# A change to a kernel

A Trainium2 kernel in raw Bass. Each change is traced through the code before it is run; then its result is given, and at the end why.

## The inputs

From the reference program:

~~~python
D_MODEL = 1024
BATCH = 1
SEQ = 512
DEPTH = 1
CHUNK = 64
N_LEFT_CHUNKS = 8
BAND = (N_LEFT_CHUNKS + 1) * CHUNK
A_HEADS = 8
A_HEAD_DIM = 64
A_WIDTH = A_HEADS * A_HEAD_DIM
REL_CLIP = 256
B_HEADS = 8
B_HEAD_DIM = 64
B_WIDTH = B_HEADS * B_HEAD_DIM
IDX_HEADS = 8
IDX_DIM = 32
TOPK_MAX = 256
Q_BLOCK = 128
ROPE_THETA = 500000.0
ROT_DIM_B = B_HEAD_DIM // 4
ROT_DIM_IDX = IDX_DIM // 4
EPS = 1e-6
NEG = -1e30
SPLIT_SIZES = (
    A_WIDTH, A_WIDTH, A_WIDTH, A_WIDTH,
    B_WIDTH, B_HEAD_DIM, B_HEAD_DIM, B_WIDTH,
    IDX_HEADS * IDX_DIM, IDX_DIM, IDX_HEADS,
    D_MODEL, D_MODEL,
)
IN_WIDTH = sum(SPLIT_SIZES)
DEPTH_2 = 2
N_MIXERS = 2
N_A_LAYERS = (DEPTH_2 + 1) // 2
N_B_LAYERS = DEPTH_2 // 2
HG_HEADS = 6
HG_KDIM = 128
HG_VDIM = 128
HG_CHUNK = 64
HG_F = HG_HEADS * HG_KDIM
HG_V = HG_HEADS * HG_VDIM
MLA_HEADS = 6
MLA_Q_LORA = 384
MLA_KV_LORA = 256
MLA_NOPE = 128
MLA_ROPE = 64
MLA_QK = MLA_NOPE + MLA_ROPE
MLA_VDIM = 128
ROPE_THETA_2 = 10000.0
MIX_W = 768
def setup_inputs(seed=0):
    out = dict(first_inputs(seed))
    for name, value in second_inputs(seed + 1).items():
        if name != "x":
            out[name + "_2"] = value
    return out
def setup_inputs(seed=0):
    import zlib
    import numpy as np
    out = dict(_drawn_inputs(seed))
    spreads = {}
    factors = {'norm_gain': 3.452,
     'b_merge': 8.0,
     'rel_bias': 5.569,
     'mix_norm_g_2': 3.402,
     'ffn_norm_g_2': 2.84,
     'mem_norm_g_2': 8.0,
     'mem_q_norm_g_2': 8.0,
     'mem_k_norm_g_2': 8.0,
     'conv_b_2': 2.913,
     'hg_lb_logits_2': 2.902,
     'hg_out_norm_g_2': 4.622,
     'mla_qa_norm_g_2': 8.0,
     'mla_kva_norm_g_2': 8.0,
     'mla_q_norm_g_2': 8.0,
     'mla_k_norm_g_2': 8.0}
    for name, (base, spread) in spreads.items():
        noise = np.random.default_rng([zlib.crc32(name.encode()), seed]).standard_normal(out[name].shape)
        drawn = base * np.exp(spread * noise) if base else spread * noise
        out[name] = __import__('jax').numpy.asarray(drawn.astype(out[name].dtype))
    for name, factor in factors.items():
        out[name] = (out[name] * factor).astype(out[name].dtype)
    return out
~~~

## The kernel

This version passes the check below. Parts that the changes do not touch are left out, as marked.

~~~python
from contextlib import ExitStack
import numpy as np
import concourse.bass as bass
from concourse import mybir
F32 = mybir.dt.float32
F32R = mybir.dt.float32r
I32 = mybir.dt.int32
I8 = mybir.dt.int8
ALU = mybir.AluOpType
ACT = mybir.ActivationFunctionType
P = 128
TOK = 512
NT = TOK // P
D = 1024
KD = D // P
# ... lines 16 to 21 left out
DH = 64
NHEAD = 8
IDXH = 8
IDXD = 32
MEM = 256
# ... lines 27 to 44 left out
        self.slabs, self.banks, self.kts, self.empties = slabs, banks, kts, empties
        self.done = slabs[-1] + 1
def plan_stream():
    jobs, emptied, n, u = {}, [], 0, 0
    count = {"act": 0, "dve": 0}
    def add(name, nslab, nbank, kts, who):
        nonlocal n, u
        jobs[name] = Job(list(range(n, n + nslab)), list(range(u, u + nbank)), kts, who)
        n += nslab
        u += nbank
# ... lines 55 to 62 stand in the diff
    for k in range(4):
        add(f"ka{k}", 1, 1, KD, "act")
    add("va", 4, NT, KD, "act")
# ... lines 66 to 111 left out
    for k in range(2):
        add(f"uv{k}", 1, NT, 2, "act")
    ffn(1)
# ... lines 115 to 121 stand in the diff
    for group, names, parts, m, nt in (("mk", [f"mk{l}{k}" for l in range(2) for k in range(2)], 1, 2, MEM // P),
                                       ("qm0", ["qm00", "qm01"], 1, 2, NT), ("ho", [f"ho{h}" for h in range(HG)], 1, 1, NT),
                                       ("cq", ["cq"], 3, 1, NT), ("ckv", ["ckv"], 2, 1, NT),
                                       ("qm1", ["qm10", "qm11"], 1, 2, NT), ("qn", [f"qn{h}" for h in range(MLH)], 2, 1, NT),
                                       ("kn", [f"kn{h}" for h in range(MLH)], 1, 1, NT)):
        groups[group] = (len(groups), names, m, nt)
# ... lines 128 to 134 left out
HEADS, GROUPS = plan_heads()
# ... lines 136 to 141 left out
def build(nc, stream, xt_in, memt_in, pars, convp, consts, rope_tabs, toep, masks8, resets, cz_in, pos_in, out):
    with ExitStack() as ctx:
        BASE = 16512
        KB = 1024
        def at(name, shape, kb, dt=F32):
            return nc.alloc_sbuf_tensor_at(name, shape, dt, offset=BASE + int(kb * KB))
        def bank(name):
            return ctx.enter_context(nc.psum_tensor(name, [P, TOK], F32))
        def sem(name):
            return ctx.enter_context(nc.semaphore(name))
# ... lines 152 to 157 left out
        CONST = at("CONST", [P, 7, P], 80)
        IDENT, ONES, BONES, ROTB, ROTI, ROTM, CHB = (CONST[:, i, :] for i in range(7))
# ... lines 160 to 164 left out
        PB = at("PB", [P, 3, TOK], 94)
        PT = at("PT", [P, 2, TOK], 100)
        SQ = at("SQ", [P, 2, TOK], 104)
        RS = at("RS", [P, TOK], 108)
        TMP = at("TMP", [P, 2, TOK], 110)
# ... lines 170 to 188 left out
        VB = at("VB", [P, NT, DH], A0 + 64)
        IW = at("IW", [P, NT, IDXH], A0 + 65)
# ... lines 191 to 199 left out
        MKT = [at(f"MKT{l}", [P, 2, MEM], A0 + 84 + 4 * l) for l in range(2)]
# ... lines 201 to 204 left out
        HB = at("HB", [P, HG, TOK], A0 + 16)
# ... lines 206 to 215 left out
        RESET = at("RESET", [P, TOK], A0 + 82)
# ... lines 217 to 238 left out
        DB = [bank(f"DB{i}") for i in range(4)]
        SC = [bank(f"SC{i}") for i in range(2)]
        TB = bank("TB")
        OB = bank("OB")
        RB = [TB, OB]
        RH = [RS, SB[:, 1, :]]
# ... lines 245 to 258 left out
        act_emptied = sem("act_emptied")
# ... lines 260 to 267 left out
        sq_done = sem("sq_done")
        ss_done = sem("ss_done")
        std_done = sem("std_done")
        rs_ready = sem("rs_ready")
        rs_spread = sem("rs_spread")
# ... lines 273 to 278 stand in the diff
        x_new = sem("x_new")
        rot_done = sem("rot_done")
# ... lines 281 to 291 left out
        o_out = sem("o_out")
# ... lines 293 to 296 left out
        hs_done = sem("hs_done")
# ... lines 298 to 317 left out
        arena_free = sem("arena_free")
        gain_done = sem("gain_done")
        cv_g = sem("cv_g")
# ... lines 321 to 326 stand in the diff
                    for e in range(2):
                        r = slice(DH * e, DH * e + DH)
                        w = P * (i + 1)
                        h = 2 * p + e
# ... lines 331 to 337 stand in the diff
                for i in range(NT):
                    for e in range(2):
                        r = slice(DH * e, DH * e + DH)
                        w = P * (i + 1)
                        off = {1: 0, 2: 256, 3: 640}.get(i, 0)
# ... lines 343 to 349 stand in the diff
            for p in range(2):
                for i in range(NT):
                    for e in range(2):
                        r = slice(DH * e, DH * e + DH)
                        h = 2 * p + e
# ... lines 355 to 361 stand in the diff
                r = slice(DH * (h % 2), DH * (h % 2) + DH)
                for i in range(NT):
                    w = P * (i + 1)
                    yield dict(qk=[(QN[:, h, P * i:P * i + P], KN[:, h, 0:w]),
# ... lines 366 to 372 stand in the diff
                         ("l", list(steps_l())), ("m1", list(steps_m(1)))):
            for s in it:
# ... lines 375 to 380 stand in the diff
        def _(sp):
            for j in range(RING):
                sp.dma_start(RAW[:, j, :], stream[j]).then_inc(raw_in[j], 16)
            with sp.Fori(1, NSLAB // RING) as it:
                for j in range(RING):
                    sp.wait_ge(lo_done, it * RING + (j - RING + 1))
                    sp.dma_start(RAW[:, j, :], stream[bass.ds(it * RING + j, 1)].rearrange("o p n -> (o p) n")
                                 ).then_inc(raw_in[j], 16)
            for m in range(KD):
                sp.wait_ge(dve_emptied, EMPTIED[JOBS[f"dn1{m}"].banks[0]][1])
# ... lines 391 to 393 left out
        def _(pool):
            def low(j, n):
                s = j % SPLIT
                pool.wait_ge(hi_done, n + 1)
                nc.gpsimd.tensor_tensor(WL[:, s, :], RAW[:, j, :], WH[:, s, :].bitcast(F32),
                                        ALU.subtract).then_inc(lo_done, 1)
# ... lines 400 to 436 left out
        def _(pe):
# ... lines 438 to 442 left out
            def feature_job(*args, **kw):
                for _ in feature_tiles(*args, **kw):
                    pass
# ... lines 446 to 463 left out
            def packed_job(name, operands):
# ... lines 465 to 468 left out
                for a, (hi, lo) in enumerate(operands):
                    wait_empty(job.banks[a])
# ... lines 471 to 478 left out
            def token_job(name, hi, lo, n, tiles=NT, xready=None):
                job = JOBS[name]
                per = job.kts // len(job.slabs)
                for j, sl in enumerate(job.slabs):
                    pe.wait_ge(lo_done, sl + 1)
                    s = sl % SPLIT
                    for kk in range(per):
                        k = j * per + kk
                        if xready is not None:
                            pe.wait_ge(xl_done, xready + k + 1)
                        for t in range(tiles):
                            if k == 0:
                                wait_empty(job.banks[t])
                            o = DB[job.banks[t] % 4][:, 0:n]
                            c, ts = slice(n * kk, n * kk + n), slice(P * t, P * t + P)
                            mm(o, hi(k)[:, ts], WH[:, s, c], start=(k == 0), stop=False)
                            mm(o, lo(k)[:, ts], WH[:, s, c], start=False, stop=False)
                            last = mm(o, hi(k)[:, ts], WL[:, s, c], start=False, stop=(k == job.kts - 1))
                    last.then_inc(slab_used, 1)
            def xh(k):
                return XH[:, k, :]
            def xl(k):
                return XL[:, k, :]
            def sum_cols(o, sq, mat, start=True, stop=True):
                m, nt = mat.shape[-1], sq.shape[-1] // P
                for t in range(nt):
                    last = mm(o[:, m * t:m * t + m], sq[:, P * t:P * t + P], mat, start=start and t == 0,
                              stop=stop and t == nt - 1)
                return last
            def spread(o, src):
                for t in range(src.shape[-1] // P):
# ... lines 510 to 526 stand in the diff
                        next(beside, None)
                    if k < n:
                        s = seg[k]
                        if s["g"] >= 2:
                            pe.wait_ge(bm_done, s["g"] - 1)
                        for a, (l, r) in enumerate(s["qk"]):
                            last = mm(SC[s["g"] % 2][:, 0:s["w"]], l, r, start=(a == 0), stop=(a == len(s["qk"]) - 1))
                        last.then_inc(qk_done, 1)
                    if 2 <= k < n + 2:
                        s = seg[k - 2]
                        if tb_read is not None and k == 2:
                            pe.wait_ge(*tb_read)
                        pe.wait_ge(nrm_done, s["g"] + 1)
                        if s["g"]:
                            pe.wait_ge(pt_done, s["g"])
                        for t in range(s["w"] // P):
                            last = nc.tensor.transpose(TB[:, P * t:P * t + P], PB[:, s["g"] % 3, P * t:P * t + P], IDENT)
                        last.then_inc(tr_done, 1)
# ... lines 545 to 552 stand in the diff
                        last.then_inc(pv_done, 1)
            def rotate(r, mat, src, ready):
                pe.wait_ge(*ready)
                if r >= 2:
                    pe.wait_ge(roped, r - 1 if r < 8 else r)
                mm(RB[r % 2 if r < 8 else 0][:, :], mat, src, start=True, stop=True).then_inc(rot_done, 1)
            def emptied(name):
                return act_emptied, EMPTIED[JOBS[name].banks[-1]][1]
            def head_sum(group, a, part=0):
                q0, names, m, nt = GROUPS[group]
                bank_, c0 = SUMS_AT[group]
                idxs = HEADS[names[a]][1]
                c = c0 + m * nt * a
                o, idx = bank_[:, c:c + m * nt], idxs[part]
                mat = BONES[:, 0:P:DH] if m == 2 else ONES[:, 0:1]
                sq = (TMP[:, a % 2, :] if group in ("qm0", "ho") else square_at(idx))[:, 0:P * nt]
                pe.wait_ge(hs_sq, idx + 1)
                if group == "kn":
                    if a == 0:
                        pe.wait_ge(kpe_sq, 1)
                    sum_cols(o, sq, mat, a == 0, False)
                    sum_cols(o, PB[:, 2, :], BONES[:, 0:1], False, a == MLH - 1).then_inc(hs_ss, 1)
                    return
                many = group == "qn"
                if many and part == 1:
                    mat = BONES[:, DH * (a % 2):DH * (a % 2) + 1]
                last = sum_cols(o, sq, mat, part == 0 and (a == 0 or not many),
                                part == len(idxs) - 1 and (a == MLH - 1 or not many))
                if not (many and part == 1 and a % 2 == 0):
                    last.then_inc(hs_ss, 1)
            def head_spread(name, bank_=None):
                q = HEADS[name][0]
                pe.wait_ge(hs_bc, q + 1)
                if q >= 2 and name[:2] != "ho":
                    pe.wait_ge(hs_done, q - 1)
                group = name[:2] if name[:2] in GROUPS else name[:3] if name[:3] in GROUPS else name
                n = P * GROUPS[group][3]
                src = HB[:, int(name[2]), :] if group == "ho" else (RS, RESET)[q % 2] if group == "qm0" else RH[q % 2]
                spread(bank_ if bank_ is not None else (SC[1], OB)[q % 2], src[:, 0:n]).then_inc(hs_rb, 1)
# ... lines 592 to 601 stand in the diff
            rotate(2, ROTI, IK[:, :], emptied("ik"))
            rotate(3, ROTB, KBT[:, :], emptied("kb"))
            feature_job("qa1", xh, xl)
# ... lines 605 to 618 left out
            for g in ("qb", "ga", "gb"):
                for k in range(4):
                    feature_job(f"{g}{k}", xh, xl)
            for k in range(KD):
                feature_job(f"za{k}", xh, xl)
                if k >= 4:
                    rotate(k, ROTB, QB[:, k - 4, :], emptied(f"qb{k - 4}"))
# ... lines 626 to 632 stand in the diff
                packed_job(f"pab{k}", [(lambda j: YAH[:, j, :], lambda j: YAL[:, j, :]),
                                       (lambda j: YBH[:, j, :], lambda j: YBL[:, j, :])])
            pe.drain().then_inc(arena_free, 1)
            pe.wait_ge(zb_used, KD)
            for k in range(KD):
                feature_job(f"o1_{k}", lambda j: MH[:, j, :], lambda j: ML[:, j, :])
# ... lines 639 to 645 left out
            for l in range(2):
                for k in range(2):
                    feature_job(f"mk{l}{k}", lambda j: XH[:, j, MEM * l:MEM * l + MEM],
                                lambda j: XL[:, j, MEM * l:MEM * l + MEM], n=MEM, xready=XLB[1] + KD * l)
# ... lines 650 to 666 stand in the diff
                token_job(f"hv{k}", xh, xl, 384)
            fill = ["qm00", "qm01"] + [f"hg{k}" for k in range(HG)]
            n = 0
            pe.wait_ge(*emptied("hv1"))
            for h in range(HG):
                for l in range(10):
# ... lines 673 to 676 left out
                    if h == HG - 1 and l in (4, 5):
                        pe.wait_ge(*emptied("hg4"))
# ... lines 679 to 698 left out
                    if l == 0:
                        beside = [feature_tiles(fill.pop(0), xh, xl) for _ in range(2 if h < 2 else 1)]
# ... lines 701 to 831 left out
            pe.wait_ge(hs_done, HEADS["kn5"][0] + 1)
            pe.wait_ge(*emptied("uv1"))
            attention(segments["l"])
            attention(segments["m1"])
            pe.wait_ge(o_out, 18)
            tail(1, lambda j: YH1[:, j, :], lambda j: YL1[:, j, :], 6)
        @block.scalar
        def _(act):
            A = nc.scalar.activation
            split_next = [0]
            def high(n, turn=0, turns=0):
# ... lines 843 to 845 left out
                A(WH[:, n % SPLIT, :], RAW[:, n % RING, :], ACT.Copy).then_inc(hi_done, 1)
# ... lines 847 to 850 left out
            def job_ready(name):
                split_past(name)
                act.wait_ge(slab_used, JOBS[name].done)
            def evac(name, dst, func=ACT.Copy, t=0, width=TOK, **kw):
# ... lines 855 to 867 stand in the diff
                for l, base in halves:
                    for k in range(KD):
                        if ni == 1 and k % 4 == 3:
                            split_past(f"o1_{2 + 2 * l + k // 4}")
                        act.wait_ge(xt_done, base + k + 1)
                        A(XH[:, k, n * l:n * l + n], TMP[:, k % 2, 0:n], ACT.Copy).then_inc(xh_done, 1)
            def head_square(idx, src, n=TOK):
                if idx >= QN0 + 4:
                    act.wait_ge(hs_ss, idx - 3)
                elif idx >= QN0:
                    act.wait_ge(hs_ss, QN0)
                elif idx >= 2:
                    act.wait_ge(hs_ss, idx - 1)
                A(square_at(idx)[:, 0:n], src, ACT.Square).then_inc(hs_sq, 1)
            def group_std(group, scale, eps):
                g, names, m, nt = GROUPS[group]
                act.wait_ge(hs_ss, HEADS[names[-1]][1][-1] + 1)
                if g >= 2:
                    act.wait_ge(hs_bc, HEADS[list(GROUPS.values())[g - 1][1][0]][0])
                bank_, c = SUMS_AT[group]
                n = m * nt * len(names)
                A(HR[:, g % 2, 0:n, 0], bank_[:, c:c + n], ACT.Sqrt, scale=scale,
                  bias=col("eps", eps)).then_inc(hs_std, len(names))
            def attention(seg, after=None):
                n = len(seg)
                for k in range(n + 2):
                    if k >= 2:
                        s = seg[k - 2]
                        g = s["g"]
                        act.wait_ge(tr_done, g + 1)
                        if g >= 2:
                            act.wait_ge(pv_done, g - 1)
                        A(PT[:, g % 2, 0:s["w"]], TB[:, 0:s["w"]], ACT.Copy).then_inc(pt_done, 1)
                    if k < n:
                        s = seg[k]
                        g = s["g"]
                        act.wait_ge(bm_done, g + 1)
                        if g >= 3:
                            act.wait_ge(tr_done, g - 2)
                        A(PB[:, g % 3, 0:s["w"]], SB[:, g % 2, 0:s["w"]], ACT.Exp, scale=-1.0,
                          bias=ST[:, g % 4:g % 4 + 1], accum_out=ST[:, 8 + g % 4:9 + g % 4]).then_inc(exp_done, 1)
                        if after is not None:
                            after(s)
# ... lines 911 to 922 left out
            A(LBC[:, 0:18], LBC[:, 0:18], ACT.Exp).then_inc(lb_e, 1)
            act.wait_ge(x_in, 16 * KD)
# ... lines 925 to 935 stand in the diff
            evac("qa0", QA[:, 0, :], scale=DH ** -0.5)
            evac("qa1", QA[:, 1, :], scale=DH ** -0.5)
            n = 0
            for i in range(1, NT):
                w = P * (i + 1)
                for h in range(IDXH):
# ... lines 942 to 944 left out
                    A(SB[:, n % 2, 0:w], SC[n % 2][:, 0:w], ACT.Relu).then_inc(irelu_done, 1)
# ... lines 946 to 963 left out
            def next_bias(s):
                if s["kind"] == "a" and s["last"] and s["grp"] < 2:
                    act.dma_start(TP[:, s["grp"], :, :], toep[s["grp"] + 2]).then_inc(toep_in[s["grp"]], 16)
# ... lines 967 to 972 left out
            act.wait_ge(arena_free, 1)
# ... lines 974 to 980 left out
            norm(1, lambda k: MRAW[:, k, :], lambda k: None, MEM, ((0, XTB[1]), (1, XTB[1] + KD)))
            split_past(f"o1_{KD - 1}")
            norm(2, None, None, halves=())
            for l in range(2):
                for k in range(2):
# ... lines 986 to 999 stand in the diff
                A(HK[:, k, :], b[:, :], ACT.Sigmoid, scale=-1.0).then_inc(act_emptied, 1)
            for k in range(HG):
                evac(f"hq{k}", HQ[:, k, :], ACT.Silu)
            act.wait_ge(lb_done, 1)
            for k in range(HG):
                act.wait_ge(act_emptied, EMPTIED[JOBS[f"hf{k}"].banks[0]][1])
                A(HB[:, k, :], HB[:, k, :], ACT.Ln, scale=LBC[:, 30 + k:31 + k], bias=LBC[:, 24 + k:25 + k]).then_inc(hf_ln, 1)
# ... lines 1007 to 1010 left out
            def head_out(h):
                act.wait_ge(ho_mm, h + 1)
                A(HQ[:, h, :], OB[:, :], ACT.Copy).then_inc(ho_out, 1)
                act.wait_ge(ho_out, h + 1)
                square(h + 2, HQ[:, h, :])
            def square(use, src):
                if use >= 2:
                    act.wait_ge(hs_ss, sq0 + use - 1)
                A(TMP[:, use % 2, :], src, ACT.Square).then_inc(hs_sq, 1)
            for h in range(HG):
                for l in range(7):
                    act.wait_ge(lv_e, 8 * h + l + 1)
                    A(SB[:, l % 2, :], SB[:, l % 2, :], ACT.Exp).then_inc(lv_x, 1)
# ... lines 1024 to 1026 left out
                A(SQ[:, h % 2, :], HB[:, h, :], ACT.Exp).then_inc(lv_x, 1)
                A(SB[:, 1, :], SB[:, 1, :], ACT.Exp).then_inc(lv_x, 1)
                if h == 0:
                    for k in range(2):
                        evac(f"qm0{k}", QM[:, k, :])
                    act.wait_ge(act_emptied, EMPTIED[JOBS["qm01"].banks[0]][1])
# ... lines 1033 to 1096 left out
            def evacuated(name, t=0):
                act.wait_ge(act_emptied, EMPTIED[JOBS[name].banks[t]][1])
# ... lines 1099 to 1108 left out
            A(PB[:, 2, :], KPE[:, :], ACT.Square).then_inc(kpe_sq, 1)
# ... lines 1110 to 1131 left out
        def _(dve):
            V = nc.vector
            chain = [0]
            def link(ins):
# ... lines 1136 to 1141 stand in the diff
                V.tensor_copy(RS[:, 0:n].rearrange("p (t n) -> p t n", n=P), NR[:, 0:nt, :].broadcast_to([P, nt, P])
# ... lines 1143 to 1150 stand in the diff
                    if a < len(srcs):
                        src, gain, _ = srcs[a]
                        if base + a >= 2:
                            dve.wait_ge(xl_done, base + a - 1)
                        V.scalar_tensor_tensor(TMP[:, a % 2, 0:n], src, gain, SC[1][:, 0:n], ALU.mult, ALU.mult).then_inc(xt_done, 1)
                    if a:
                        src, _, (k, c) = srcs[a - 1]
                        dve.wait_ge(xh_done, base + a)
                        V.tensor_tensor(XL[:, k, c], TMP[:, (a - 1) % 2, 0:n], XH[:, k, c].bitcast(F32),
                                        ALU.subtract).then_inc(xl_done, 1)
            def x_norm(ni, gain):
                norm(ni, [(X[:, k, :], col(gain, k), (k, slice(0, TOK))) for k in range(KD)])
            def split_out(hi, lo, src, signal=None):
                link(V.tensor_copy(hi, src))
                last = V.tensor_tensor(lo, src, hi.bitcast(F32), ALU.subtract)
                if signal is None:
                    link(last)
                else:
                    last.then_inc(signal, 1)
            def rope(r, x, cos, sin):
# ... lines 1171 to 1175 left out
                V.tensor_tensor(x, x, TMP[:, 0, :], ALU.add).then_inc(roped, 1)
            def add_to_x(name, k):
                j = JOBS[name]
                dve.wait_ge(slab_used, j.done)
                V.tensor_tensor(X[:, k, :], X[:, k, :], DB[j.banks[0] % 4][:, :], ALU.add).then_inc(dve_emptied, 1)
                dve.wait_ge(dve_emptied, EMPTIED[j.banks[0]][1])
                sq = PB[:, 2, :] if k == 0 else PB[:, 1, :]
# ... lines 1183 to 1189 stand in the diff
                n = m * nt * len(names)
                link(V.reciprocal(HR[:, g % 2, 0:n, 0], HR[:, g % 2, 0:n, 0]))
            def head_copy(group, a, dst=None):
                g, names, m, nt = GROUPS[group]
                q = HEADS[names[a]][0]
# ... lines 1195 to 1201 left out
            def head_root(name, n=TOK):
                q = HEADS[name][0]
                dve.wait_ge(hs_rb, q + 1)
# ... lines 1205 to 1220 stand in the diff
                    if k < n:
                        s = seg[k]
                        g = s["g"]
                        if s["kind"] == "a" and s["first"]:
                            dve.wait_ge(toep_in[s["grp"] % 2], 16 * (1 + s["grp"] // 2))
                        dve.wait_ge(qk_done, g + 1)
                        if g >= 2:
                            dve.wait_ge(exp_done, g - 1)
                        V.tensor_tensor_reduce(out=SB[:, g % 2, 0:s["w"]], in0=SC[g % 2][:, 0:s["w"]], in1=s["bias"],
                                               scale=-1.0, scalar=3.0e38, op0=ALU.add, op1=ALU.min,
                                               accum_out=ST[:, g % 4:g % 4 + 1]).then_inc(bm_done, 1)
                    if 1 <= k <= n:
                        s = seg[k - 1]
                        g = s["g"]
                        dve.wait_ge(exp_done, g + 1)
                        link(V.reciprocal(ST[:, 16 + g % 4:17 + g % 4], ST[:, 8 + g % 4:9 + g % 4]))
# ... lines 1237 to 1243 stand in the diff
            lg = [PAR[:, c0 + HG * j:c0 + HG * j + HG] for j in range(3)]
            mx, lb, om = LBC[:, 18:24], LBC[:, 24:30], LBC[:, 30:36]
# ... lines 1246 to 1249 left out
            V.tensor_tensor(LBC[:, 12:18], lg[2], mx, ALU.subtract).then_inc(lb_e, 1)
# ... lines 1251 to 1256 left out
            V.tensor_scalar(mx, om, float(P ** -0.5), None, ALU.mult).then_inc(lb_done, 1)
# ... lines 1258 to 1291 left out
            dve.wait_ge(o_out, 8)
            for k in range(KD):
                j = JOBS[f"pab{k}"]
                dve.wait_ge(slab_used, j.done)
                V.tensor_tensor(TMP[:, 0, :], DB[j.banks[0] % 4][:, :], ZA[:, k, :], ALU.mult).then_inc(dve_emptied, 1)
                dve.wait_ge(act_emptied, EMPTIED[JOBS[f"zb{k}"].banks[0]][1])
                V.tensor_tensor(TMP[:, 1, :], DB[j.banks[1] % 4][:, :], SQ[:, k % 2, :], ALU.mult).then_inc(dve_emptied, 1)
                dve.wait_ge(dve_emptied, EMPTIED[j.banks[1]][1])
# ... lines 1300 to 1304 left out
            norm(1, [(MRAW[:, k, :], col(f"mem{l}", k), (k, slice(MEM * l, MEM * l + MEM)))
                     for l in range(2) for k in range(KD)])
            for k in range(2, KD):
                add_to_x(f"o1_{k}", k)
            dve.wait_ge(std_done, 3)
# ... lines 1310 to 1316 stand in the diff
                for k in range(2):
                    if 2 * l + k < 3:
# ... lines 1319 to 1326 stand in the diff
                dve.wait_ge(hf_ln, k + 1)
                link(V.tensor_scalar(HK[:, k, :], HK[:, k, :], LBC[:, 18 + k:19 + k], None, ALU.mult))
                link(V.tensor_tensor_scan(HB[:, k, :], RESET[:, :], HB[:, k, :], 0.0, ALU.mult, ALU.add))
            V.drain().then_inc(decays_ready, 1)
            link(V.memset(PT[:, :, :], 0.0))
            link(V.tensor_copy(MSK[:, :, :], MSKI[:, :, :]))
            dve.wait_ge(act_emptied, EMPTIED[JOBS["hq5"].banks[0]][1])
            def query_norm(k):
                r = DB[(JOBS["hg5"].banks[0] + k + 1) % 4][:, :]
                dve.wait_ge(hs_rb, HEADS[f"qm0{k}"][0] + 1)
                V.scalar_tensor_tensor(QM[:, k, :], QM[:, k, :], col("mq0"), r, ALU.mult, ALU.mult).then_inc(hs_done, 1)
# ... lines 1338 to 1412 left out
            def tail(l, ni, gain):
# ... lines 1414 to 1420 left out
                V.drain().then_inc(cv_g, 2)
                with dve.Fori(0, FF // 2) as it:
                    for jj in range(2):
                        pair = it * 2 + (base + jj)
                        for e, dst in ((0, SB), (1, PB)):
# ... lines 1426 to 1428 left out
                            dve.wait_ge(cv_i, it * 4 + (2 * base + j + 1))
                            V.scalar_tensor_tensor(y[:, 1:TOK], u[:, 0:TOK - 1], w[:, 4 * e + 1:4 * e + 2], y[:, 1:TOK],
                                                   ALU.mult, ALU.add).then_inc(dve_chain, 1)
                            dve.wait_ge(dve_chain, it * 6 + (c0 + 3 * jj + e + 1))
                            V.scalar_tensor_tensor(y[:, 2:TOK], u[:, 0:TOK - 2], w[:, 4 * e:4 * e + 1], y[:, 2:TOK],
                                                   ALU.mult, ALU.add).then_inc(dve_emptied, 1)
                        dve.wait_ge(dve_emptied, it * 4 + (d0 + 2 * jj + 1))
                        dve.wait_ge(cv_s, pair + 1)
                        V.tensor_tensor(TMP[:, jj, :], PT[:, jj, :], PB[:, jj, :], ALU.mult).then_inc(cv_g, 1)
# ... lines 1438 to 1440 left out
                        V.tensor_copy(gh, TMP[:, jj, :]).then_inc(dve_chain, 1)
                        dve.wait_ge(dve_chain, it * 6 + (c0 + 3 * jj + 3))
                        V.tensor_tensor(gl, TMP[:, jj, :], gh.bitcast(F32), ALU.subtract).then_inc(g_done, 1)
# ... lines 1444 to 1447 left out
                with dve.Fori(0, KD // 4) as it:
                    for j in range(4):
                        dve.wait_ge(slab_used, it * 12 + (s0 + 3 * j + 3))
                        x = X[:, bass.ds(it * 4 + j, 1), :].rearrange("p o n -> p (o n)")
                        V.tensor_tensor(x, x, DB[(u0 + j) % 4][:, :], ALU.add).then_inc(dve_emptied, 1)
                        if l == 0:
                            dve.wait_ge(dve_emptied, it * 4 + EMPTIED[u0 + j][1])
                            V.tensor_tensor(PB[:, 1, :], x, x, ALU.mult).then_inc(dve_chain, 1)
                            dve.wait_ge(dve_chain, it * 8 + (c1 + 2 * j + 1))
                            V.tensor_tensor(PB[:, 2, :], PB[:, 2, :], PB[:, 1, :], ALU.add).then_inc(dve_chain, 1)
# ... lines 1458 to 1464 stand in the diff
            dve.wait_ge(pos_ready, 16)
            link(V.tensor_copy(PT[:, 0, :], POSI[:, :]))
            link(V.tensor_scalar(PT[:, 1, :], PT[:, 0, :], col("inv"), None, ALU.mult))
            ang = PT[:, 1, :]
            for i, (dst, quarter) in enumerate(((PB[:, 0, :], 0.0), (PB[:, 2, :], 0.25))):
# ... lines 1470 to 1482 left out
            dve.wait_ge(hs_done, HEADS["cq"][0] + 1)
# ... lines 1484 to 1489 left out
            dve.wait_ge(hs_done, HEADS["ckv"][0] + 1)
            dve.wait_ge(act_emptied, EMPTIED[JOBS["kpe"].banks[0]][1])
# ... lines 1492 to 1495 left out
            for k in range(2):
                r = head_root(f"qm1{k}")
                V.scalar_tensor_tensor(QM1[:, k, :], QM1[:, k, :], col("mq1"), r, ALU.mult, ALU.mult).then_inc(hs_done, 1)
# ... lines 1499 to 1503 left out
            for h in range(MLH):
# ... lines 1505 to 1508 left out
                V.scalar_tensor_tensor(QR[half, h // 2, :], QR[half, h // 2, :], col("qn", 1)[half], r[half], ALU.mult,
                                       ALU.mult).then_inc(hs_done, 1)
            dve.wait_ge(hs_done, HEADS["qn5"][0] + 1)
# ... lines 1512 to 1515 left out
            for h in range(MLH):
# ... lines 1517 to 1520 left out
                V.tensor_tensor(KR[half, h // 2, :], KPR[half, :], r[half], ALU.mult).then_inc(hs_done, 1)
# ... lines 1522 to 1524 left out
def host_layout(inputs):
# ... lines 1526 to 1529 left out
    qa, ka, va, ga, qb, kb, vb, gb, iq, ik, iw, za, zb = (w_in[:, o[i]:o[i + 1]] for i in range(13))
# ... lines 1531 to 1533 left out
    def feature(name, w):
        t = tiles(w)
        for a, n in enumerate(JOBS[name].slabs):
            part = t[:, 8 * a:8 * a + 8, :]
            stream[n, :, :part.shape[1] * P] = part.reshape(P, -1)
# ... lines 1539 to 1541 left out
    def token(name, w):
        t, slabs = tiles(w), JOBS[name].slabs
        per = t.shape[1] // len(slabs)
        for a, n in enumerate(slabs):
            part = t[:, per * a:per * a + per, :]
# ... lines 1547 to 1553 stand in the diff
    feature("kb", np.concatenate([kb] * 2, 1))
    for name, w in (("qa", qa), ("ka", ka), ("qb", qb), ("ga", ga), ("gb", gb)):
        for k in range(4):
            feature(f"{name}{k}", c(w, k))
    token("va", va)
# ... lines 1559 to 1658 left out
def kernel(**inputs):
# ... lines 1660 to 1663 left out
    for name, a in host_layout(inputs).items():
        a = np.ascontiguousarray(a)
        arrays[f"in_{name}_dram"] = a
        args.append(nc.dram_tensor(f"in_{name}_dram", a.shape, mybir.dt.from_np(a.dtype), kind="ExternalInput").ap())
# ... lines 1668 to 1672 left out
~~~

## The check

Each version is built for the chip and then run in the instruction-level simulator with its race detector on. The run must end, and the outputs must be finite and agree with the reference within bounds. A version can fail by a data race, a semaphore race, a deadlock, NaN or inf, wrong values, a read of memory that it has not written, or a refusal by the build. The simulator fills memory that was never written with NaN and refuses most reads of bytes that still belong to an earlier tile. The race detector takes semaphore waits and drains, with what follows from them, as order. Queue order serves between TensorE's matmuls and transposes, except in the row-tile case below; on another engine it does not order a compute instruction's write after an earlier compute instruction's read, whatever the distance. It also counts as data races, when nothing orders them, two engines on one PSUM bank and 32-partition quadrant, reads included; two matmuls from different row tiles of one tiling mode into one bank and quadrant; and two Pool instructions in which different Q7 cores both read or both write the same 16 partitions, the cores being counted from each operand's start partition. A wait on an engine's compute instruction covers its earlier compute instructions. Most reads of SBUF or PSUM bytes last written under another tensor's name are refused, padding included.

## Change 1, to the kernel above

~~~diff
--- before.py
+++ after.py
@@ -55,8 +55,7 @@
         for _ in range(nbank):
             count[who] += 1
             emptied.append((who, count[who]))
-    add("vbiw", 1, NT, KD, "act")
-    for k in ("iq0", "iq1", "ik", "kb"):
+    for k in ("vbiw", "iq0", "iq1", "ik", "kb"):
         add(k, 1, 1, KD, "act")
     for k in range(4):
         add(f"qa{k}", 1, 1, KD, "act")
@@ -115,7 +114,8 @@
     return jobs, emptied, n
 JOBS, EMPTIED, NSLAB = plan_stream()
 NSLAB = -(-(NSLAB + SPLIT) // RING) * RING
-SUMS = {0: 0, 1: KD, 2: 2 * KD, 3: 2 * KD + 1, 4: 3 * KD + 1, 5: 3 * KD + 2, 6: 3 * KD + 3}
+SQB = {0: 0, 1: KD, 3: 2 * KD}
+ACC = {0: 0, 1: KD - 1, 2: 2 * (KD - 1), 3: 2 * KD - 1, 4: 3 * KD - 2, 5: 3 * KD - 1, 6: 3 * KD}
 XLB = {0: 0, 1: KD, 3: 3 * KD, 4: 4 * KD, 5: 5 * KD, 6: 6 * KD}
 def plan_heads():
     plan, idx, groups = {}, 0, {}
@@ -273,6 +273,8 @@
         hs_bc = sem("hs_bc")
         hs_rb = sem("hs_rb")
         kpe_sq = sem("kpe_sq")
+        vb_turned = sem("vb_turned")
+        acc_done = sem("acc_done")
         xt_done = sem("xt_done")
         xh_done = sem("xh_done")
         xl_done = sem("xl_done")
@@ -321,6 +323,7 @@
         hg_silu = sem("hg_silu")
         reset_ready = sem("reset_ready")
         out_done = sem("out_done")
+        OUT2 = (OB, DB[3])
         def steps_a():
             for p in range(4):
                 for i in range(NT):
@@ -331,7 +334,7 @@
                         yield dict(qk=[(QA[r, p, P * i:P * i + P], KA[r, p, 0:w])], w=w,
                                    bias=TP[:, p % 2, e, TOK - w:TOK],
                                    v=[VA[:, s, DH * h:DH * h + DH] for s in range(i + 1)],
-                                   o=OB[r, P * i:P * i + P], first=(i == 0 and e == 0), last=(i == NT - 1 and e == 1),
+                                   bank=OUT2[p % 2], o=OUT2[p % 2][r, P * i:P * i + P], first=(i == 0 and e == 0), last=(i == NT - 1 and e == 1),
                                    kind="a", grp=p)
         def steps_b():
             for p in range(4):
@@ -343,7 +346,7 @@
                         yield dict(qk=[(QB[r, p, P * i:P * i + P], KBT[r, 0:w])], w=w,
                                    bias=CHB if i == 0 else MB[:, off:off + w],
                                    v=[VB[:, s, :] for s in range(i + 1)],
-                                   o=OB[r, P * i:P * i + P], first=(i == 0 and e == 0), last=(i == NT - 1 and e == 1),
+                                   bank=OUT2[p % 2], o=OUT2[p % 2][r, P * i:P * i + P], first=(i == 0 and e == 0), last=(i == NT - 1 and e == 1),
                                    kind="b", grp=p)
         def steps_m(l):
             q = QM if l == 0 else QM1
@@ -355,7 +358,7 @@
                         yield dict(qk=[(q[r, p, P * i:P * i + P], MKT[l][r, p, :])], w=MEM,
                                    bias=CZ[:, 0:MEM],
                                    v=[MVT[l][:, s, DH * h:DH * h + DH] for s in range(2)],
-                                   o=OB[r, P * i:P * i + P], first=(i == 0 and e == 0), last=(i == NT - 1 and e == 1),
+                                   bank=OB, o=OB[r, P * i:P * i + P], first=(i == 0 and e == 0), last=(i == NT - 1 and e == 1),
                                    kind=f"m{l}", grp=p)
         def steps_l():
             for h in range(MLH):
@@ -366,7 +369,7 @@
                                    (QR[r, h // 2, P * i:P * i + P], KR[r, h // 2, 0:w])], w=w,
                                bias=CZ[:, TOK - w:TOK],
                                v=[MV[:, s, P * h:P * h + P] for s in range(i + 1)],
-                               o=OB[:, P * i:P * i + P], first=(i == 0), last=(i == NT - 1),
+                               bank=OUT2[h % 2], o=OUT2[h % 2][:, P * i:P * i + P], first=(i == 0), last=(i == NT - 1),
                                kind="l", grp=h)
         segments, g, grp = {}, 0, 0
         for name, it in (("ab", list(steps_a()) + list(steps_b())), ("m0", list(steps_m(0))),
@@ -375,6 +378,9 @@
                 s["g"], s["group"] = g, grp
                 g += 1
                 grp += s["last"]
+            two, first_group = name in ("ab", "l"), it[0]["group"]
+            for s in it:
+                s["left"] = s["group"] - (two and s["group"] > first_group)
             segments[name] = it
         block = ctx.enter_context(nc.Block())
         @block.sync
@@ -510,17 +516,12 @@
                     last = mm(o[:, P * t:P * t + P], src[:, P * t:P * t + P], IDENT, start=True, stop=True)
                 return last
             def norm_sum(q, n=TOK):
-                if q in (2, 4, 5, 6):
-                    pe.wait_ge(sq_done, SUMS[q] + 1)
-                    sum_cols(SC[0], PB[:, 2, :], ONES[:, 0:1]).then_inc(ss_done, 1)
-                    return
-                for k in range(KD):
-                    pe.wait_ge(sq_done, SUMS[q] + k + 1)
-                    sum_cols(SC[0], SQ[:, k % 2, 0:n], ONES[:, 0:1], k == 0, k == KD - 1).then_inc(ss_done, 1)
+                pe.wait_ge(acc_done, ACC[q] + (KD - 1 if q in SQB else 1))
+                sum_cols(SC[0], PB[:, 0 if q in SQB else 2, 0:n], ONES[:, 0:1]).then_inc(ss_done, 1)
             def norm_spread(q, n=TOK):
                 pe.wait_ge(rs_ready, q + 1)
                 spread(SC[1], RS[:, 0:n]).then_inc(rs_spread, 1)
-            def attention(seg, tb_read=None, beside=None):
+            def attention(seg, tb_read=None, beside=None, bank_free=None):
                 n = len(seg)
                 for k in range(n + 3):
                     if beside is not None and k >= 3 and k % 2 == 1:
@@ -545,8 +546,10 @@
                     if 3 <= k < n + 3:
                         s = seg[k - 3]
                         pe.wait_ge(pt_done, s["g"] + 1)
-                        if s["first"] and s["group"]:
-                            pe.wait_ge(o_out, s["group"])
+                        if s["first"] and s["left"]:
+                            pe.wait_ge(o_out, s["left"])
+                        if s["first"] and k < 40 and bank_free is not None:
+                            pe.wait_ge(*bank_free)
                         nv = s["w"] // P
                         for t in range(nv):
                             last = mm(s["o"], s["v"][t], PT[:, s["g"] % 2, P * t:P * t + P], start=(t == 0), stop=(t == nv - 1))
@@ -592,10 +595,16 @@
             pe.wait_ge(consts_in, 16 * 4)
             norm_sum(0)
             norm_spread(0)
-            token_job("vbiw", xh, xl, 72, xready=0)
-            for k in ("iq0", "iq1", "ik", "kb"):
+            feature_job("vbiw", xh, xl, xready=0)
+            feature_job("iq0", xh, xl)
+            pe.wait_ge(*emptied("vbiw"))
+            for t in range(NT):
+                last = nc.tensor.transpose(TB[:, 128 * t:128 * t + 72], SQ[0:72, 1, P * t:P * t + P], IDENT[0:72, 0:72])
+            last.then_inc(vb_turned, 1)
+            for k in ("iq1", "ik", "kb"):
                 feature_job(k, xh, xl)
             pe.wait_ge(tabs_in, 16 * 4)
+            pe.wait_ge(vb_turned, 2)
             rotate(0, ROTI, IQ[:, 0, :], emptied("iq0"))
             rotate(1, ROTI, IQ[:, 1, :], emptied("iq1"))
             feature_job("qa0", xh, xl)
@@ -626,7 +635,7 @@
             pe.wait_ge(roped, 8)
             pe.wait_ge(irelu_done, n)
             pe.wait_ge(*emptied("va"))
-            attention(segments["ab"])
+            attention(segments["ab"], bank_free=emptied("za7"))
             pe.wait_ge(o_out, 8)
             for k in range(KD):
                 feature_job(f"zb{k}", xh, xl)
@@ -650,17 +659,16 @@
                 token_job(f"mv{l}", lambda j: XH[:, j, MEM * l:MEM * l + MEM],
                           lambda j: XL[:, j, MEM * l:MEM * l + MEM], MEM, tiles=2)
             pe.drain().then_inc(arena_free, 1)
-            for a in range(4):
-                head_sum("mk", a)
-            pe.wait_ge(x_new, KD)
-            for l in range(2):
-                for k in range(2):
-                    head_spread(f"mk{l}{k}")
             norm_sum(3)
-            pe.wait_ge(hs_done, 4)
             norm_spread(3)
             for k in range(HG):
                 feature_job(f"hf{k}", xh, xl, xready=XLB[3] if k == 0 else None)
+                if k == 0:
+                    for a in range(4):
+                        head_sum("mk", a)
+                if k == 1:
+                    for a in range(4):
+                        head_spread(f"mk{a // 2}{a % 2}")
             for k in range(HG):
                 feature_job(f"hq{k}", xh, xl)
             for k in range(2):
@@ -855,13 +863,12 @@
                 job_ready(name)
                 A(dst, DB[JOBS[name].banks[t] % 4][:, 0:width], func, **kw).then_inc(act_emptied, 1)
             def norm(ni, src, ready, n=TOK, halves=((0, 0),)):
-                sums = 1 if src is None else KD
                 for k in range(KD) if src is not None else ():
                     ready(k)
-                    if k >= 2:
-                        act.wait_ge(ss_done, SUMS[ni] + k - 1)
-                    A(SQ[:, k % 2, 0:n], src(k), ACT.Square).then_inc(sq_done, 1)
-                act.wait_ge(ss_done, SUMS[ni] + sums)
+                    if k >= 3:
+                        act.wait_ge(acc_done, ACC[ni] + k - 2)
+                    A(SQ[:, k % 2, 0:n] if k else PB[:, 0, 0:n], src(k), ACT.Square).then_inc(sq_done, 1)
+                act.wait_ge(ss_done, ni + 1)
                 if ni:
                     act.wait_ge(rs_ready, ni)
                 A(NR[:, 0:n // P, 0], SC[0][:, 0:n // P], ACT.Sqrt, scale=1.0 / D, bias=col("eps")).then_inc(std_done, 1)
@@ -925,11 +932,12 @@
             act.wait_ge(consts_in, 16 * 4)
             norm(0, lambda k: X[:, k, :], lambda k: None)
             job_ready("vbiw")
-            for t in range(NT):
-                b = DB[JOBS["vbiw"].banks[t] % 4]
-                A(VB[:, t, :], b[:, 0:DH], ACT.Copy)
-                A(IW[:, t, :], b[:, DH:DH + IDXH], ACT.Copy, scale=float(IDXH ** -0.5 * IDXD ** -0.5)).then_inc(act_emptied, 1)
+            A(SQ[0:72, 1, :], DB[JOBS["vbiw"].banks[0] % 4][0:72, :], ACT.Copy).then_inc(act_emptied, 1)
             evac("iq0", IQ[:, 0, :])
+            act.wait_ge(vb_turned, 1)
+            turned = TB[:, :].rearrange("p (t n) -> p t n", n=P)
+            A(IW[:, :, :], turned[:, :, DH:DH + IDXH], ACT.Copy, scale=float(IDXH ** -0.5 * IDXD ** -0.5))
+            A(VB[:, :, :], turned[:, :, 0:DH], ACT.Copy).then_inc(vb_turned, 1)
             evac("iq1", IQ[:, 1, :])
             evac("ik", IK[:, :])
             evac("kb", KBT[:, :])
@@ -986,14 +994,13 @@
                     evac(f"mk{l}{k}", MKT[l][:, k, :], width=MEM)
                 for t in range(2):
                     evac(f"mv{l}", MVT[l][:, t, :], t=t, width=MEM)
-            act.wait_ge(x_new, KD)
-            for l in range(2):
-                for k in range(2):
-                    act.wait_ge(act_emptied, EMPTIED[JOBS[f"mk{l}{k}"].banks[0]][1])
-                    head_square(HEADS[f"mk{l}{k}"][1][0], MKT[l][:, k, :], MEM)
-            group_std("mk", 1.0 / DH, 0)
             norm(3, lambda k: X[:, k, :], lambda k: act.wait_ge(x_new, k + 1), halves=((0, XTB[3]),))
             for k in range(HG):
+                if k == 1:
+                    for a in range(4):
+                        act.wait_ge(act_emptied, EMPTIED[JOBS["mv1"].banks[1]][1])
+                        head_square(HEADS[f"mk{a // 2}{a % 2}"][1][0], MKT[a // 2][:, a % 2, :], MEM)
+                    group_std("mk", 1.0 / DH, 0)
                 job_ready(f"hf{k}")
                 b = DB[JOBS[f"hf{k}"].banks[0] % 4]
                 A(HB[:, k, :], b[:, :], ACT.Sigmoid)
@@ -1136,6 +1143,11 @@
                 chain[0] += 1
                 ins.then_inc(dve_chain, 1)
                 dve.wait_ge(dve_chain, chain[0])
+            def add_square(ni, k, n=TOK):
+                dve.wait_ge(sq_done, SQB[ni] + k + 1)
+                if k > 1:
+                    dve.wait_ge(acc_done, ACC[ni] + k - 1)
+                V.tensor_tensor(PB[:, 0, 0:n], PB[:, 0, 0:n], SQ[:, k % 2, 0:n], ALU.add).then_inc(acc_done, 1)
             def norm_root(ni, n=TOK):
                 nt = n // P
                 link(V.reciprocal(NR[:, 0:nt, :], NR[:, 0:nt, :]))
@@ -1143,8 +1155,11 @@
                               ).then_inc(rs_ready, 1)
                 dve.wait_ge(rs_spread, ni + 1)
             def norm(ni, srcs):
+                n = srcs[0][0].shape[-1]
+                if ni in (0, 1):
+                    for k in range(1, KD):
+                        add_square(ni, k, n)
                 dve.wait_ge(std_done, ni + 1)
-                n = srcs[0][0].shape[-1]
                 norm_root(ni, n)
                 base = XTB[ni]
                 for a in range(len(srcs) + 1):
@@ -1183,7 +1198,7 @@
                 link(V.tensor_tensor(sq, X[:, k, :], X[:, k, :], ALU.mult))
                 if k:
                     last = V.tensor_tensor(PB[:, 2, :], PB[:, 2, :], sq, ALU.add)
-                    link(last) if k < KD - 1 else last.then_inc(sq_done, 1)
+                    link(last) if k < KD - 1 else last.then_inc(acc_done, 1)
             def group_roots(group):
                 g, names, m, nt = GROUPS[group]
                 dve.wait_ge(hs_std, HEADS[names[-1]][0] + 1)
@@ -1205,16 +1220,22 @@
                 return (SC[1], OB)[q % 2][:, 0:n]
             def group_out(s):
                 dve.wait_ge(pv_done, s["g"] + 1)
-                p = s["grp"]
+                p, src = s["grp"], s["bank"][:, :]
                 if s["kind"] in "ab":
                     gate, hi, lo = (GA, YAH, YAL) if s["kind"] == "a" else (GB, YBH, YBL)
-                    link(V.tensor_tensor(TMP[:, 0, :], OB[:, :], gate[:, p, :], ALU.mult))
-                    split_out(hi[:, p, :], lo[:, p, :], TMP[:, 0, :], o_out)
+                    t = p
+                    link(V.tensor_tensor(TMP[:, 0, :], src, gate[:, p, :], ALU.mult))
+                    src = TMP[:, 0, :]
+                    yield
                 else:
                     hi, lo, t = {"m0": (YH, YL, 6 + p), "m1": (YH1, YL1, 6 + p), "l": (YH1, YL1, p)}[s["kind"]]
-                    split_out(hi[:, t, :], lo[:, t, :], OB[:, :], o_out)
+                link(V.tensor_copy(hi[:, t, :], src))
+                yield
+                V.tensor_tensor(lo[:, t, :], src, hi[:, t, :].bitcast(F32), ALU.subtract).then_inc(o_out, 1)
+                if src is not s["bank"]:
+                    dve.wait_ge(o_out, s["group"] + 1)
             def attention(seg, beside=None):
-                n = len(seg)
+                n, leaving = len(seg), []
                 for k in range(n + 4):
                     for _ in range(2 if beside is not None and k >= 2 else 0):
                         next(beside, None)
@@ -1237,7 +1258,12 @@
                         V.tensor_scalar(PB[:, g % 3, 0:s["w"]], PB[:, g % 3, 0:s["w"]], ST[:, 16 + g % 4:17 + g % 4],
                                         None, ALU.mult).then_inc(nrm_done, 1)
                     if k >= 4 and seg[k - 4]["last"]:
-                        group_out(seg[k - 4])
+                        leaving.append(group_out(seg[k - 4]))
+                    if leaving and next(leaving[0], "left") == "left":
+                        leaving.pop(0)
+                for group in leaving:
+                    for _ in group:
+                        pass
                 dve.wait_ge(tr_done, seg[-1]["g"] + 1)
             dve.wait_ge(consts_in, 16 * 4)
             c0 = COLS["lb"][0]
@@ -1310,7 +1336,11 @@
             norm_root(2)
             for k in range(KD):
                 V.scalar_tensor_tensor(X[:, k, :], X[:, k, :], col("final_gain", k), SC[1][:, :], ALU.mult, ALU.mult).then_inc(x_new, 1)
-            dve.wait_ge(x_new, KD)
+                if k >= 2:
+                    add_square(3, k - 1)
+            add_square(3, KD - 1)
+            dve.wait_ge(arena_free, 2)
+            x_norm(3, "mix0")
             group_roots("mk")
             head_copy("mk", 0)
             for l in range(2):
@@ -1319,8 +1349,6 @@
                         head_copy("mk", 2 * l + k + 1)
                     r = head_root(f"mk{l}{k}", MEM)
                     V.scalar_tensor_tensor(MKT[l][:, k, :], MKT[l][:, k, :], col(f"mk{l}"), r, ALU.mult, ALU.mult).then_inc(hs_done, 1)
-            dve.wait_ge(arena_free, 2)
-            x_norm(3, "mix0")
             dve.wait_ge(hg_in, 32)
             dve.wait_ge(lb_done, 1)
             for k in range(HG):
@@ -1458,7 +1486,7 @@
                             dve.wait_ge(dve_chain, it * 8 + (c1 + 2 * j + 2))
                 if l == 0:
                     chain[0] += 2 * KD
-                    V.drain().then_inc(sq_done, 1)
+                    V.drain().then_inc(acc_done, 1)
             tail(0, 4, "ffn0")
             x_norm(5, "mix1")
             ang, turns, arg = PB[:, 0, :], PB[:, 1, :], PB[:, 2, :]
@@ -1547,7 +1575,7 @@
             stream[n, :, :per * w.shape[1]] = part.reshape(P, -1)
     def c(w, k):
         return w[:, P * k:P * k + P]
-    token("vbiw", np.concatenate([vb, iw], 1))
+    feature("vbiw", np.concatenate([vb, iw, np.zeros((D, P - DH - IDXH), np.float32)], 1))
     feature("iq0", c(iq, 0))
     feature("iq1", c(iq, 1))
     feature("ik", np.concatenate([ik] * 4, 1))
~~~

### Trace

1. The diff, in its order.
- `vbiw` becomes a feature job: 1 slab, 1 bank.
- `SUMS` gives way to `SQB` and `ACC`; semaphores `vb_turned` and `acc_done` are new.
- `OUT2 = (OB, DB[3])`: steps a, b and l alternate banks; steps m stay on `OB`. `s["left"]` replaces `s["group"]` in the PV wait.
- `norm_sum` reads one accumulated square row in `PB`. PE attention gains `bank_free`.
- `vbiw` is transposed through `SQ[0:72,1]` and `TB` into `VB` and `IW`.
- The mk head sums and spreads move after hf0 and hf1. ScalarE's norm squares into `PB[:,0]` and `SQ`, and its mk squares move to k == 1.
- VectorE gets `add_square`; `group_out` becomes a generator advanced once per trip through `leaving`. Norm 3 moves ahead of the mk work.
- Other accumulated norms signal `acc_done`; the host packs `vbiw` padded to 128 columns.

2. Are the `vbiw` path's sizes and legality sound? `vb` 64 + `iw` 8 + 56 zeros = 128 columns, 8 k-tiles, 1024 per slab. ScalarE copies `DB[...][0:72, :]` to `SQ[0:72,1,:]` and increments `act_emptied` once, matching one bank in the plan. Each transpose has input [72,128], identity [72,72] and output [128,72] at 128t. The readers take columns 0:64 and 64:72 of each block, all written. The fp32 writes and PSUM reads are legal for their engines.

3. Is `vb_turned` ordered? PE makes it 1, ScalarE waits for 1 and makes it 2 on the later copy, and PE waits for 2 before `rotate(0)` writes `TB`. Only PE can give the first increment. `SQ[:,1]` was last read by VectorE's square add 7, and `ss_done` 1 follows `acc_done` 7. `VB` is used on PE after `pt_done`, a later ScalarE increment. These orders hold. The exact hidden reader of `IW` is not printed.

4. Do the norm counts agree? `sq_done` has 8 increments each for norms 0, 1, 3, at bases 0, 8, 16. `acc_done` has 7, 7, 1, 7, 1, 1, 1, giving bases 0, 7, 14, 15, 22, 23, 24; `ACC` evaluates to the same. In norm 0, square 3 overwrites `SQ[:,1]` after `acc_done` 1, the add of square 1. A middle trip, k = 5, waits for 3, the add of square 3 in the same slot. The last, k = 7, waits for 5. The adds to `PB[:,0]` wait for the preceding add. Sound.

5. Can norm 3 block between VectorE and ScalarE? VectorE at k = 2 has issued `x_new` 3, then add 1 needs `sq_done` 18; ScalarE needs only `x_new` 2 for that. ScalarE's square 3 needs `acc_done` 16, which this add gives, and `x_new` 4, issued on VectorE's next trip. The final add needs `sq_done` 24, which follows `x_new` 8, so it also replaces the removed VectorE wait on `x_new`. No cycle.

6. What of the moved mk work? PE does hf0, then sums waiting for `hs_sq` 1 to 4; ScalarE squares right after evacuating hf0. Then `hs_ss` 4 permits the std, and VectorE, already past `x_norm(3)`, gives `hs_bc`. The mk00 spread into `SC[1]` comes after that increment, hence after VectorE's norm reads of `SC[1]`. `SUMS_AT` is left out; hf0's `xl_done` wait puts the sums behind norm 3's reads of either `SC` bank.

7. Is the second output bank ordered? In ab, group 0 uses `OB`, group 1 `DB[3]`, group 2 `OB` with `left` = 1, so group 0's read is over; group 7 has `left` = 6, group 5's release. `emptied("za7")` covers earlier evacuations of `DB[3]`. For l, the first group's full wait, the `hs_done` wait for `kn5` and `emptied("uv1")` cover the start, and later `left` = group − 1 matches alternation. The Trainium skill makes concurrent access of two engines to one bank and quadrant an error; these waits separate them.

8. Does the new `group_out` generator finish its work? For kinds a and b it runs multiply, yield, copy, yield, subtract with `o_out`: three trips. For l and m it runs copy, yield, subtract with `o_out`: two trips. `src is not s["bank"]` compares an access pattern with a handle, so the extra wait always runs, for a value just issued: `o_out` group + 1. That is harmless. Only `leaving[0]` advances, and groups of at least four steps leave enough time for three trips.

9. Does delaying `o_out` by one trip fit a segment with a single bank? m0 and m1 have 2 × 4 × 2 = 16 steps, n = 16. Group one is steps 0 to 7, group two starts at step 8. `two` is true only for "ab" and "l", so `left` = `group`. For m1, groups before it number 8 + 2 + 6 = 16, so its groups are 16 and 17, and step 8 needs `o_out` 17.

PE at k = 11 issues QK of step 11, the transpose of step 9, then for step 8 meets `pe.wait_ge(o_out, s["left"])`. QK of step 12 stands at k = 12, behind this wait in PE's instruction stream.

VectorE at k = 11 handles bias of step 11 and normalisation of step 10, both available. Step 7 has `last`, so the generator is appended; `next` executes `link(V.tensor_copy(hi...))` and stops at `yield`. `o_out` is still 16. At k = 12, which is below 16, VectorE first executes `dve.wait_ge(qk_done, g + 1)` for step 12; the second `next`, carrying the subtract and `then_inc(o_out, 1)`, comes only at the end of that trip.

So PE waits for `o_out` 17 before issuing QK 12, and VectorE waits for QK 12 before issuing `o_out` 17. The final flush of `leaving` is outside the loop and is never reached.

10. Could something else break the cycle? `o_out` is incremented once per group, in `group_out`, and `qk_done` for step 12 comes only from PE's own later matmul. A `beside` generator on VectorE advances at the top of the trip and carries no group release. Before the change `group_out` ran entirely at k = 11, with `o_out` issued before the k = 12 wait. For m0 the same numbers hold with groups 8 and 9: step 8 waits for `o_out` 9. Its PE call is in left-out lines, though `attention` is the only printed consumer of segments; m1's call is printed. In ab and l the one-group slack prevents this: PE's wait for group G names G − 1 releases, which happened a full group earlier.

11. Weighing: the norm, transpose and second-bank changes close by their waits. The split release in the single-bank m segments forms a two-engine cycle on every schedule. It should be met first in m0, and in m1 at the latest, as a run that cannot end.

Verdict before the run: it deadlocks (chance of passing: 3 in 100).

### Result

The version deadlocked.

~~~text
DeadlockException: Deadlock detected!
simulate(): machine quiescent with 18 timeline(s) still parked — deadlock:
  Core 0: PE waits for DVE, DVE waits for PE.
  The program has branches, so an instruction said to be still to come may never run.
  Core 0: PE is stuck at I-4380 (Matmult, kernel.py:555): o_out (Sem143) is 8 and must be >= 9. DVE I-11039 (TensorTensor, kernel.py:1234) would add 1, but comes 5 instructions after I-11033, where DVE is stuck; 9 more instructions would add to it.
  Core 0: DVE is stuck at I-11033 (EventSemaphore, just before kernel.py:1250): qk_done (Sem136) is 76 and must be >= 77. PE I-4383 (Matmult, kernel.py:534) would add 1, but comes 2 instructions after I-4380, where PE is stuck; 43 more instructions would add to it.
  Core 0: SP is stuck at I-12297 (FusedRegOps, just before kernel.py:393): lo_done (Sem105) is 99 and must be >= 100. PL I-391 (TensorTensor, kernel.py:404) would add 1, but PL is stuck at it; 4 more instructions would add to it.
  Core 0: PL is stuck at I-391 (TensorTensor, kernel.py:404): hi_done (Sem104) is 99 and must be >= 100. ACT I-8298 (Activation, kernel.py:854) would add 1, but comes 21 instructions after I-8267, where ACT is stuck; 
~~~

## Trying a fix

Step 9 found this cycle, in m0: PE lacks `o_out` 9 before group 9's first PV, and DVE lacks `qk_done` 77, step 12's QK (64 + 13). SP and Pool starve behind ACT. Single-bank kinds must release within one trip; alternating banks can keep the split.

~~~diff
--- before.py
+++ after.py
@@ -1231,5 +1231,6 @@
                     hi, lo, t = {"m0": (YH, YL, 6 + p), "m1": (YH1, YL1, 6 + p), "l": (YH1, YL1, p)}[s["kind"]]
                 link(V.tensor_copy(hi[:, t, :], src))
-                yield
+                if s["kind"] in "abl":
+                    yield
                 V.tensor_tensor(lo[:, t, :], src, hi[:, t, :].bitcast(F32), ALU.subtract).then_inc(o_out, 1)
                 if src is not s["bank"]:
~~~

For m0 and m1 the first `next` now runs copy and subtract, so `o_out` 9 and later 17 come at k = 11, after `pv_done` from PE's k = 10 and before DVE asks for step 12's QK. Counts stay at 18, and a, b and l keep their slack of one group. What remains is a fault that the deadlock hid, in the alternating l segment on `DB[3]` or in left-out lines; the printed waits there agree. Chance of passing: 86 in 100.

The patched version passed the check.

The run confirms that the kernel ends and passes once kinds m0 and m1 skip the `yield`; the patched version was not run on a chip. The patch cures the fault and gives up only the spreading of `group_out` over two trips in those kinds. "Single-bank kinds must release within one trip" is too strong: a release at the top of trip 12, before `dve.wait_ge(qk_done, g + 1)`, would also break the cycle.

## Why change 1 failed

The deciding rule comes from the code: a cycle closes when each engine's wait stands before the increment that the other needs. Before the change `group_out` ran whole in trip 11, so `o_out` was issued ahead of the next wait for `qk_done`. The Trainium skill's hang page ("Debugging Trainium Hangs") names unsatisfiable semaphore waits as a cause of hangs, so a chip would hang too (not run).

The trace in hindsight. The trace's verdict was right. Step 9 decided it on m1's numbers, and step 10 carried them over to m0, where the run stopped.

These hold when recounted: the `ACC` bases 0, 7, 14, 15, 22, 23, 24; `sq_done` 18 and 24 and `acc_done` 16 in step 5; `left` 1 and 6 in step 7; the three and two trips in step 8.

Step 10 noted that m0's PE call is left out; the result settles that it runs this `attention`. Step 3 left the reader of `IW` open, and step 6 noted that `SUMS_AT` is left out. The patched version passes with both passages unchanged.

To carry over. When a release in a software-pipelined loop is spread over several trips, check for each segment that no wait standing before the release, in whichever trip, depends on an instruction which the other engine has queued behind its own wait for that release. Segments with one output bank need this check separately from those whose wait was relaxed for two banks.
